# Gated linear attention block with squared-ReLU MLP and final normalization

A Trainium2 kernel in Tile, and a series of changes to it. Each change is traced through the code, then its result is given.

The kernel takes 256 tokens of width 2048 through gated linear attention with four heads, a squared-ReLU MLP with 8192 hidden units, and a final normalization. Weights land by DMA in `raw` tiles, ScalarE and VectorE split them into F32R high and low halves, and TensorE adds three product terms per block into PSUM. The MLP runs as two generators, `up` and `down`, over 8 rounds; `up` goes `LEAD` = 18 steps ahead, and then one `next(steps, None)` is taken for each `yield` of `down`. Where `by_sums` is true, a `down` step uses seven block products of forms made by `form_sums` and weights combined by `weight_sums`; for the keys in `MADE_DOWN` those weight sums are formed early by `jobs` and kept in the DRAM tiles `made`. The framework derives semaphores and slot releases from the accesses, and `tc.issue_after` fixes order within one engine.

## The inputs

The reference program's inputs, by name, type and shape:

~~~text
x: float32 [1, 256, 2048]
gla_norm: float32 [1, 2048]
gla_w_in: float32 [1, 2048, 6160]
gla_w_gate_up: float32 [1, 16, 1024]
gla_b_gate: float32 [1, 1024]
gla_o_norm: float32 [1, 512]
gla_w_out: float32 [1, 2048, 2048]
s5_norm: float32 [0, 2048]
s5_w_in: float32 [0, 2048, 1024]
s5_lam_re: float32 [0, 64, 64]
s5_lam_im: float32 [0, 64, 64]
s5_log_dt: float32 [0, 64]
s5_b_re: float32 [0, 64, 64, 16]
s5_b_im: float32 [0, 64, 64, 16]
s5_c_re: float32 [0, 64, 16, 64]
s5_c_im: float32 [0, 64, 16, 64]
s5_d: float32 [0, 1024]
s5_w_out: float32 [0, 1024, 4096]
mlp_norm: float32 [1, 2048]
mlp_w_up: float32 [1, 2048, 8192]
mlp_w_down: float32 [1, 8192, 2048]
final_norm: float32 [2048]
~~~

## The kernel

This version passes the check below. Parts that the changes do not touch are left out, as marked.

~~~python
from collections import deque
from contextlib import ExitStack, contextmanager
import concourse.bass as bass
import concourse.tile as tile
from concourse import mybir
from concourse._compat import with_exitstack
from concourse.masks import make_identity
F32 = mybir.dt.float32
F32R = mybir.dt.float32r
AF = mybir.ActivationFunctionType
ALU = mybir.AluOpType
P = 128
T = 256
NT = T // P
D = 2048
KT = D // P
HEADS = 4
DK = 256
DV = 512
KEYW = HEADS * DK
RANK = 16
CHUNK = 64
GATE_TEMP = 16.0
HID = 8192
EPS = 1e-6
G = 1024
GT = 512
WMAX = G + RANK
SLOT = 1088
WRAP = 16
ROW = 320
CUT = 12
OFF = 48
EVEN = (5, 6)
MR = 2 * GT
ROUNDS = HID // MR
WARM = 8
FINE = 3
@with_exitstack
def tile_gla_mlp(ctx, tc, x, xt, cols, w_vg, w_in, w_gate, w_out, w_up, w_down, final_norm, out):
    nc = tc.nc
    const = ctx.enter_context(tc.tile_pool(name="const", bufs=1))
    big = ctx.enter_context(tc.tile_pool(name="big", bufs=2))
    mid = ctx.enter_context(tc.tile_pool(name="mid", bufs=1))
    wpool = ctx.enter_context(tc.tile_pool(name="wpool", bufs=5))
    tmp = ctx.enter_context(tc.tile_pool(name="tmp", bufs=2))
    st = ctx.enter_context(tc.tile_pool(name="st", bufs=3))
    psum = ctx.enter_context(tc.tile_pool(name="psum", bufs=1, space=bass.MemoryType.PSUM))
    dram = ctx.enter_context(tc.tile_pool(name="dram", bufs=1, space=bass.MemoryType.DRAM))
    acc_free, aux_free = deque(range(6)), deque([6, 7])
    def psum_bank(i, name="acc"):
        return psum.tile([P, 512], F32, tag=f"b{i}", name=name)
    def acc_banks(n):
        acc_free.rotate(-n)
        return [psum_bank(acc_free[k - n]) for k in range(n)]
    def aux_bank():
        aux_free.rotate(-1)
        return psum_bank(aux_free[-1], "aux")
    side, jobs = deque(), deque()
    def pump(n=1):
        with tc.issue_after(last_hi[0].ins), tc.issue_after(last_lo[0].ins):
            for _ in range(n):
                if side:
                    side.popleft()()
            if jobs:
                jobs.popleft()()
    def flush():
        while side:
            side.popleft()()
    last_mm, newest, ordered = [None], [None], [False]
    last_load, last_hi, last_lo, last_sum, last_end = [None], [None], [None], [None], [None]
    def copy_hi(to, raw):
        with ExitStack() as order:
            if last_end[0]:
                order.enter_context(tc.issue_after(last_end[0]))
            if ordered[0]:
                order.enter_context(tc.issue_after(last_hi[0].ins))
            last_hi[0] = nc.scalar.copy(to, raw)
    def slots():
        return [wpool.tile([P, SLOT], F32R, tag=i, name=i) for i in ("hi", "lo")]
    def parts(raw, n, to, pieces=None):
        hi, lo = to
        for s in (slice(*p) for p in pieces or [(0, n)]):
            copy_hi(hi[:, s], raw[:, s])
            with ExitStack() as order:
                if last_sum[0]:
                    order.enter_context(tc.issue_after(last_sum[0]))
                last_lo[0] = nc.vector.tensor_tensor(lo[:, s], raw[:, s], hi[:, s].bitcast(F32), op=ALU.subtract)
        return hi, lo
    n_raw = [None]
    def raw_tile():
        if n_raw[0] is not None:
            n_raw[0] += 1
            if n_raw[0] % 7 == 0:
                return wpool.tile([P, G], F32, tag="more", name="raw", bufs=1)
        return wpool.tile([P, WMAX], F32, tag="raw", name="raw", bufs=6)
    def weights(src, n, pieces=None, room=None, gap=None):
        to = room or slots()
        raw = raw_tile()
        loads, pieces = pieces or ([(0, n)], [(0, n)])
        for s in (slice(*p) for p in loads):
            dst = raw[:, s]
            if len(src.shape) == 3:
                dst = dst.rearrange("p (i c) -> p i c", i=2)
                with ExitStack() as order:
                    if n_raw[0] == 7:
                        order.enter_context(tc.issue_after(last_load[0].ins))
                    last_load[0] = nc.sync.dma_start(out=dst, in_=src)
                between = SLOT - OFF - 2 * GT if gap else 0
                to = [a[:, OFF - between : OFF + 2 * GT + between].rearrange("p (i c) -> p i c", i=2)[:, :, between:] for a in to]
                copy_hi(to[0], dst)
                with ExitStack() as order:
                    if last_sum[0]:
                        order.enter_context(tc.issue_after(last_sum[0]))
                    last_lo[0] = nc.vector.tensor_tensor(to[1], dst, to[0].bitcast(F32), op=ALU.subtract)
                return to
            else:
                last_load[0] = (nc.sync if last_load[0] else nc.scalar).dma_start(out=dst, in_=src[:, s])
        return parts(raw, n, to, pieces)
    def halves(o, x, w, first, last):
        n = w.shape[-1]
        for c in range(0, n, T) if n % T == 0 else (0,):
            m = slice(c, c + T) if n % T == 0 else slice(0, n)
            nc.tensor.matmul(o[:, m], x, w[:, m], start=first and c == 0, stop=last, skip_group_check=True)
    def natural(row, source, n, cuts, pumps=1, ahead=None, order=range(KT)):
        acc = acc_banks(NT * len(cuts))
        acc = [acc[t * len(cuts) : (t + 1) * len(cuts)] for t in range(NT)]
        for step, kt in enumerate(order):
            wh, wl = weights(source(kt), n, ahead and ahead(kt))
            terms = lambda t: [(row(kt, t)[x], (wh, wl)[y]) for x, y in ((0, 0), (0, 1), (1, 0))]
            if ahead and step == 0:
                for c, (lo, hi) in enumerate(cuts):
                    for i in (0, 2, 1):
                        for t in range(NT):
                            s, w = terms(t)[i]
                            halves(acc[t][c], s, w[:, lo:hi], i == 0, False)
            else:
                odd = [c for c, (lo, hi) in enumerate(cuts) if (hi - lo) % T]
                for group in ([c for c in range(len(cuts)) if c not in odd], odd):
                    for t in range(NT):
                        for i, (s, w) in enumerate(terms(t)):
# ... lines 142 to 147 left out
    def pair_of(w, kp, c0, even):
        return weights(w[2 * kp * P : 2 * (kp + 1) * P, c0 : c0 + GT].rearrange("(i p) c -> p i c", p=P), 2 * GT, gap=kp in even)
    def turned(row, w, c0, even=(0,), acc=None):
        acc = acc or acc_banks(GT // P // 2)
        for kp in range(KT // 2):
            wh, wl = pair_of(w, kp, c0, even)
            for i in range(2):
                kt = 2 * kp + i
                ah, al = row(kt)
                for j in range(GT // P):
                    s = slice(j * P, (j + 1) * P)
                    o = acc[j // 2][:, j % 2 * T : (j % 2 + 1) * T]
                    for n, (u, m) in enumerate(((wh, ah), (wh, al), (wl, ah))):
                        nc.tensor.matmul(
                            o, u[:, i, s], m, start=kt == 0 and n == 0 and j % 2 == 0,
                            stop=kt == KT - 1 and n == 2, skip_group_check=True,
                        )
                if kt < KT - 1:
                    pump()
        return acc
    def weight_sums(u):
        nc.vector.tensor_tensor(u[:, 2], u[:, 0], u[:, 2], op=ALU.subtract)
        return nc.vector.tensor_tensor(u[:, 1::2], u[:, 1::2], u[:, 2:3].to_broadcast([P, 2, T]), op=ALU.subtract)
    MADE_OUT = ()
    MADE_DOWN = ((1, 1), (1, 2), (1, 3))
    made = {}
    def make_sums(key, src):
        made[key] = dram.tile([2, P, G], F32, tag=f"made{len(made)}", name="made")
        raw, to = [], []
        def high():
            raw.append(raw_tile()[:, :G])
            with tc.issue_after(last_load[0].ins):
                last_load[0] = nc.sync.dma_start(out=raw[0].rearrange("p (i c) -> p i c", i=2), in_=src)
            u = raw[0].rearrange("p (f s) -> p f s", f=4)
            nc.vector.tensor_tensor(u[:, 0], u[:, 0], u[:, 1], op=ALU.add)
            weight_sums(u)
            to.extend(slots())
            nc.scalar.copy(to[0][:, :G], raw[0])
            nc.gpsimd.dma_start(out=made[key][0], in_=to[0][:, :G].bitcast(F32))
        def low():
            nc.vector.tensor_tensor(to[1][:, :G], raw[0], to[0][:, :G].bitcast(F32), op=ALU.subtract)
            nc.gpsimd.dma_start(out=made[key][1], in_=to[1][:, :G].bitcast(F32))
        return high, low
    def make_all():
        pair = lambda w, c0, g: w[c0 : c0 + 2 * P, g * GT : (g + 1) * GT].rearrange("(i p) c -> p i c", p=P)
        todo = [make_sums((None, g, kp), pair(w_out, 2 * kp * P, g)) for g, kp in MADE_OUT]
        todo += [make_sums((ROUNDS - 1, g, kp), pair(w_down, (ROUNDS - 1) * MR + 2 * kp * P, g)) for g, kp in MADE_DOWN]
        for high, low in todo:
            jobs.extend([high, low, lambda: None])
    HALF = [(0, 512), (512, 1024)]
    def even_at(a, b):
        order = [kt for kt in range(KT) if kt not in EVEN]
        order.insert(a, EVEN[0])
        order.insert(b, EVEN[1])
        return order
    def rows(w, c0, n=G, r0=0):
        return lambda kt: w[r0 + kt * P : r0 + (kt + 1) * P, c0 : c0 + n]
    colt = const.tile([P, 44], F32, name="colt")
    nc.scalar.dma_start(out=colt, in_=cols)
    g1 = lambda kt: colt[:, kt : kt + 1]
    g2 = lambda kt: colt[:, KT + kt : KT + kt + 1]
    go = lambda i: colt[:, 2 * KT + i : 2 * KT + i + 1]
    bg = lambda i: colt[:, 2 * KT + 4 + i : 2 * KT + 5 + i]
    ones = const.tile([P, P], F32, name="ones")
    nc.vector.memset(ones, 1.0)
    warm = aux_bank()
    for _ in range(WARM):
        nc.tensor.matmul(warm[:, :P], ones, ones, start=True, stop=True)
    one = const.tile([P, 1], F32, name="one")
    nc.scalar.copy(one, ones[:, :1])
    ident = const.tile([P, P], F32, name="ident")
    make_identity(nc, ident)
    mhalf = const.tile([P, 33], F32, name="mhalf")[:, :1]
    nc.gpsimd.memset(mhalf, -0.5)
    zz = big.tile([P, 2, 8, T], F32, tag="C", name="zz")
    kab = big.tile([P, 2, 8, T], F32, tag="C", name="kab")
    xs = [
        [
            big.tile([P, n * ROW + 64], F32R, tag=k + i, name="x" + k, bufs=1)[:, OFF : OFF + n * ROW].rearrange("p (k t) -> p k t", t=ROW)
# ... lines 227 to 230 left out
    def x_row(kt, lo, hi):
        return [a[:, kt - CUT * (kt >= CUT), lo:hi] for a in xs[kt >= CUT]]
    stream_x = lambda kt: x_row(kt, WRAP, WRAP + T)
    xe_gt = mid.tile([P, 4 * T], F32R, tag="ee", name="xe_gt")
    xe = xe_gt[:, : 2 * T].rearrange("p (i k s) -> p i k s", i=2, k=2)
    def plain_x(kt, t):
        return x_row(kt, t * P, (t + 1) * P)
    def row_x(kt, t):
        if kt in EVEN and t == 0:
            return [xe[:, i, EVEN.index(kt)] for i in range(2)]
        return plain_x(kt, t)
    def wrap_input(part, lo, hi):
        h, l = (a[:, lo:hi] for a in xs[part])
        nc.scalar.copy(h[:, :, T : T + WRAP], h[:, :, :WRAP].bitcast(F32))
        nc.vector.tensor_copy(l[:, :, T : T + WRAP], l[:, :, :WRAP].bitcast(F32))
    def from_bank(dst, bank):
        b = bank.rearrange("p (i t) -> p i t", i=2)
        nc.scalar.copy(dst[:, :, WRAP:T], b[:, :, : T - WRAP])
        nc.vector.tensor_copy(dst[:, :, :WRAP], b[:, :, T - WRAP :])
# ... lines 250 to 254 left out
    def input_tile(kt):
        if kt in x_loads:
            s = slice(x_done[0], x_loads[kt])
            with ExitStack() as order:
                if kt >= 7:
                    order.enter_context(tc.issue_after(last_load[0].ins))
                nc.sync.dma_start(out=xr[:, s, :], in_=xv[:, s, :])
            x_done[0] = x_loads[kt]
        with ExitStack() as order:
# ... lines 264 to 279 left out
    h = const.tile([P, NT, D], F32, name="h")
    GR = 64 + RANK
    wgu = mid.tile([GR, KEYW], F32, tag="db", name="wgu")
    wgs = mid.tile([GR, KEYW + 64], F32R, tag="qt", name="wgs")[:, OFF : OFF + KEYW]
    r1 = const.tile([P, NT], F32, name="r1")
    r1k = const.tile([P, NT], F32, name="r1k")
    def clear_gate():
        nc.gpsimd.memset(wgu, 0.0)
        nc.gpsimd.memset(gn, 0.0)
    def load_h(t, half):
        c = slice(half * G, (half + 1) * G)
        with tc.issue_after(last_load[0].ins):
            nc.sync.dma_start(out=h[:, t, c], in_=x[t * P : (t + 1) * P, c])
    def load_gate():
        for p in (0, 32, 64):
            with tc.issue_after(last_load[0].ins):
                nc.sync.dma_start(out=wgu[p : p + RANK, :], in_=w_gate)
    ms1 = st.tile([P, NT], F32, name="ms1")
    def rsqrt(dst, ms):
        nc.gpsimd.tensor_tensor(dst, ms, mhalf, op=ALU.pow)
    def token_ssq(t):
        nc.scalar.activation(
            kab[:, 0].rearrange("p b c -> p (b c)"), h[:, t, :], AF.Square,
            accum_out=ms1[:, t : t + 1],
        )
    def token_rsqrt():
        nc.vector.tensor_scalar(ms1, ms1, 1.0 / D, EPS, op0=ALU.mult, op1=ALU.add)
        for t in range(NT):
            rsqrt(r1[:, t : t + 1], ms1[:, t : t + 1])
        nc.vector.tensor_scalar(r1k, r1, DK ** -0.5, None, op0=ALU.mult)
    def split_gate():
        nc.scalar.copy(wgs, wgu)
        nc.vector.tensor_tensor(wgs[64:GR, :], wgu[64:GR, :], wgs[64:GR, :].bitcast(F32), op=ALU.subtract)
# ... lines 313 to 316 left out
    vh = big.tile([P, NT, D], F32R, tag="B", name="vh")
    vl = big.tile([P, NT, D], F32R, tag="B", name="vl")
    gn = tmp.tile([P, NT, GR], F32, tag="t512", name="gn", bufs=1)
    def put_v(bank, n, t, c0):
        nc.scalar.activation(vh[:, t, c0 : c0 + n], bank[:, :n], AF.Copy, scale=r1[:, t : t + 1])
        nc.vector.scalar_tensor_tensor(
            vl[:, t, c0 : c0 + n], bank[:, :n], r1[:, t : t + 1],
            vh[:, t, c0 : c0 + n].bitcast(F32), op0=ALU.mult, op1=ALU.subtract,
        )
# ... lines 326 to 336 left out
    dq = const.tile([P, 8, 2], F32, name="dq")
# ... lines 338 to 341 left out
    def turn_gate():
        b = acc_banks(1)[0]
        for t in range(NT):
            nc.tensor.transpose(b[:GR, t * P : (t + 1) * P], gn[:, t, :], ident)
        nc.scalar.copy(gt, b[:GR, :T])
        m = slice(32, 32 + RANK)
        nc.vector.tensor_tensor(gt[m, :], b[m, :T], gt[m, :].bitcast(F32), op=ALU.subtract)
# ... lines 349 to 359 left out
    def part(i):
        return slice(i * KEYW, (i + 1) * KEYW), slice(4 * i, 4 * i + 4)
    def gate_exp():
        nc.scalar.activation(z0, z0, AF.Exp, scale=-1.0)
    def gate_ln():
        nc.scalar.activation(z0, z0, AF.Ln, bias=1.0)
    def gate_log(i):
        o, _ = part(i)
        nc.vector.tensor_tensor(z1[:, o], z1[:, o], z0[:, o], op=ALU.subtract)
    def gate_scan(c):
        for lo, hi, before in ((0, P, 0.0), (T - CHUNK, T, 0.0), (P, T - CHUNK, zz[:, 0, c, T - 1 :])):
            nc.vector.tensor_tensor_scan(
                zz[:, 0, c, lo:hi], ones[:, : hi - lo], zz[:, 1, c, lo:hi], before, op0=ALU.mult, op1=ALU.add
            )
    def gate_spans(i):
        _, c = part(i)
        end = z0c[:, c, 1:3, CHUNK - 1 :].to_broadcast([P, 4, 2, P])
        nc.vector.tensor_tensor(z1v[:, c], end, z0v[:, c], op=ALU.subtract)
    def gate_spans_even():
        nonlocal db
        db = mid.tile([P, 8, 2, CHUNK], F32, tag="db", name="db")
        end = z0c[:, :, 0::3, CHUNK - 1 :].to_broadcast([P, 8, 2, CHUNK])
        nc.vector.tensor_tensor(db, end, z0c[:, :, 0::3, :], op=ALU.subtract)
    def gate_decays():
        nc.scalar.activation(z1, z1, AF.Exp, scale=1.0 / GATE_TEMP)
    def gate_decays_even():
        nc.scalar.activation(db, db, AF.Exp, scale=1.0 / GATE_TEMP)
        nc.scalar.activation(dq, z0v[:, :, 1, CHUNK - 1 :: CHUNK], AF.Exp, scale=1.0 / GATE_TEMP)
# ... lines 388 to 396 left out
    def decay_k(c):
        kc = kab[:, 0, c].rearrange("p (b s) -> p b s", b=4)
        kb = kab[:, 1, c, :P].rearrange("p (b s) -> p b s", b=2)
        nc.vector.tensor_tensor(kb, kc[:, 0::3], db[:, c], op=ALU.mult)
        nc.vector.tensor_tensor(kab[:, 0, c], kab[:, 0, c], zz[:, 1, c], op=ALU.mult)
# ... lines 402 to 407 left out
    QW = T + 3 * CHUNK
    qt = mid.tile([P, 8, QW], F32, tag="qt", name="qt")
# ... lines 410 to 423 left out
    at = big.tile([P, 2, HEADS, 3 * P + 64], F32R, tag="C", name="at")
    ath, atl = ([at[:, i, hd, OFF : OFF + 3 * P] for hd in range(HEADS)] for i in range(2))
    def scores(hd, banks=None):
        ba, bb = banks or (aux_bank(), aux_bank())
        c0 = 2 * hd
        def mm(o, k, q):
            for c in range(2):
                nc.tensor.matmul(o, kab[:, k[0], c0 + c, k[1] : k[1] + P], q(qt[:, c0 + c]), start=c == 0, stop=c == 1)
# ... lines 432 to 434 left out
        a_h, a_l = ath[hd], atl[hd]
        first, last = slice(0, CHUNK), slice(CHUNK, P)
        for t, parts, b, src, dst, n in (
            (0, slice(0, P), ba, CHUNK, CHUNK, 3 * CHUNK),
            (0, first, bb, P, 0, CHUNK),
            (1, slice(0, P), bb, 0, T, CHUNK),
            (1, last, bb, T - CHUNK, T + CHUNK, CHUNK),
        ):
            o = slice(dst, dst + n)
            nc.scalar.activation(a_h[parts, o], b[parts, src : src + n], AF.Copy, scale=r1[parts, t : t + 1])
            nc.vector.scalar_tensor_tensor(
                a_l[parts, o], b[parts, src : src + n], r1[parts, t : t + 1], a_h[parts, o].bitcast(F32),
                op0=ALU.mult, op1=ALU.subtract,
            )
        for a in (a_h, a_l):
            nc.gpsimd.memset(a[last, :CHUNK].bitcast(F32), 0.0)
            nc.gpsimd.memset(a[first, T + CHUNK :].bitcast(F32), 0.0)
    def two_scores(hd):
        spare = [psum_bank(i, "aux") for i in list(acc_free)[:2]]
        scores(hd)
        scores(hd + 1, spare)
    side.extend([nothing] * 4 + [lambda: two_scores(0), nothing, lambda: two_scores(2)])
    make_all()
    acc = natural(row_x, rows(w_in, 3 * KEYW), G, HALF, order=even_at(9, 11))
# ... lines 459 to 462 left out
    on = big.tile([P, NT, D], F32, tag="C", name="on")
    def attend(hd, t):
        o = aux_bank()
        blocks = [(0, 0)] if t == 0 else [(0, P), (1, T)]
        vs = slice(hd * DV, (hd + 1) * DV)
        n = 0
        for src, lo in blocks:
            a_h, a_l = (a[hd][:, lo : lo + P] for a in (ath, atl))
            for s, v in ((a_h, vh), (a_h, vl), (a_l, vh)):
                halves(o, s, v[:, src, vs], n == 0, n == 3 * len(blocks) - 1)
                n += 1
        ss = st.tile([P, 1], F32, tag="oss", name="oss")
        sq = tmp.tile([P, DV], F32, tag="t512", name="sq", bufs=1)
        nc.scalar.activation(sq, o, AF.Square, scale=r1k[:, t : t + 1], accum_out=ss)
        nc.vector.tensor_scalar(ss, ss, 1.0 / DV, EPS, op0=ALU.mult, op1=ALU.add)
        rs = st.tile([P, 1], F32, tag="ors", name="ors")
        rsqrt(rs, ss)
        nc.vector.tensor_scalar(on[:, t, vs], o, r1k[:, t : t + 1], rs, op0=ALU.mult, op1=ALU.mult)
    side.extend([lambda: None] + [lambda hd=hd, t=t: attend(hd, t) for hd in range(HEADS) for t in range(NT)])
    oth = otl = None
    some = mid.tile([P, 7, 512], F32, tag="qt", name="some")
    def gate_out(acc, c0):
        for c in range(2):
            for t in range(NT):
                lo = c0 + 512 * c
                s = some[:, 2 * c + t]
                nc.scalar.activation(s, acc[t][c], AF.Silu, scale=r1[:, t : t + 1])
                nc.vector.tensor_tensor(on[:, t, lo : lo + 512], on[:, t, lo : lo + 512], s, op=ALU.mult)
    S3, S2, S1, S4, A12, A11, A22, A21 = range(8)
    def form_sums(f, tt):
        tt(f[:, S3], f[:, A21], f[:, A11], ALU.subtract)
        tt(f[:, S2 : S1 + 1], f[:, A22 : A22 + 1].to_broadcast([P, 2, P]), f[:, 0::7], ALU.add)
        tt(f[:, S4], f[:, A12], f[:, S2], ALU.subtract)
    FORMED = (0, 1, 7)
    in_forms = lambda a: a.rearrange("p (f s) -> p f s", f=8)
    raw_forms = [in_forms(some[:, 4:6].rearrange("p a b -> p (a b)")), in_forms(mid.tile([P, G], F32, tag="db", name="form"))]
    def turn_pair(kp, bank, gain, to):
        raw_form = raw_forms[kp == 1]
        for i in range(2):
            s = bank[:, i * T : (i + 1) * T].rearrange("p (t s) -> p t s", t=NT)
            nc.scalar.activation(raw_form[:, A12 + 1 - i :: 2], s, AF.Copy, scale=gain(2 * kp + i))
        form_sums(raw_form, lambda o, x, y, op: nc.vector.tensor_tensor(o, x, y, op=op))
        nc.scalar.copy(to[0], raw_form)
        nc.vector.tensor_tensor(to[1], raw_form, to[0].bitcast(F32), op=ALU.subtract)
    def turn(src, row, gain, q, forms_of=None, banks=None):
        bs = banks or [aux_bank(), aux_bank()]
        for i in range(4):
            kt, b, o = 4 * q + i, bs[i // 2], i % 2 * T
            for t in range(NT):
                newest[0] = nc.tensor.matmul(
                    b[:, o + t * P : o + (t + 1) * P], src[:, t, kt * P : (kt + 1) * P], ident, is_transpose=True,
                    start=i % 2 == t == 0, stop=i % 2 == t == 1, skip_group_check=True,
                ).ins
        for kp in (2 * q, 2 * q + 1):
            if forms_of and kp in FORMED:
                turn_pair(kp, bs[kp - 2 * q], gain, forms_of(kp))
                continue
            for kt in (2 * kp, 2 * kp + 1):
# ... lines 521 to 524 left out
                nc.scalar.activation(dh, s, AF.Copy, scale=gain(kt))
                nc.vector.scalar_tensor_tensor(dl, s, gain(kt), dh.bitcast(F32), op0=ALU.mult, op1=ALU.subtract)
    once_x = lambda kt, t: (plain_x if kt == EVEN[1] else row_x)(kt, t)
    acc = natural(once_x, rows(w_in, 4 * KEYW), G, HALF, order=even_at(0, 6))
    flush()
    gate_out(acc, 0)
    oth, otl = (big.tile([P, KT * T + 192], F32R, tag="B", name="ot" + i) for i in "hl")
    of_pairs = big.tile([P, 4 * G + 64], F32R, tag="C", name="of")[:, OFF:-16].rearrange("p (b i f s) -> p b i f s", b=2, i=2, f=8)
    BOTH = (4, 5)
    def forms_o(kp):
        if kp < 2:
            return [of_pairs[:, kp, i] for i in range(2)]
        return [a[:, OFF : OFF + G].rearrange("p (f s) -> p f s", f=8) for a in (oth, otl)]
    def place_o(kt):
        e = BOTH[0]
        if kt in BOTH:
            return e * T + 64 + (kt - e) * (T + 64), P + OFF
        return kt * T + (OFF if kt < e else OFF + 128), P
    def row_o(kt, t):
        if kt // 2 in FORMED:
            return [a[:, (A11, A21)[t] - kt % 2] for a in forms_o(kt // 2)]
        o, d = place_o(kt)
        return [a[:, o + t * d : o + t * d + P] for a in (oth, otl)]
    def turned_o(kt):
        o, d = place_o(kt)
        return [a[:, o : o + 2 * d].rearrange("p (t s) -> p t s", t=NT)[:, :, :P] for a in (oth, otl)]
    gain_o = lambda kt: go(kt % 4)
    def turns(src, row, gain, q0):
        return [f for q in (q0, q0 + 1) for f in (nothing, lambda q=q: turn(src, row, gain, q))]
    two = lambda a: a.rearrange("p (f s) -> p f s", f=2)
    out_banks = {}
    def begin_out(g):
        for t in range(NT):
            out_banks[g, t] = bank = psum_bank(out_ids[2 * (g % 2) + t])
            nc.scalar.copy(bank, h[:, t, g * GT : (g + 1) * GT])
    def spare_out(g):
        return [psum_bank(out_ids[2 * (1 - g % 2) + t], "aux") for t in range(NT)]
# ... lines 562 to 571 left out
    hs = const.tile([P, NT, 4], F32, name="hs")
    GROUPS = D // GT
    comb = some[:, 0:3].rearrange("p a b -> p (a b)").rearrange("p (f s) -> p f s", f=6)
    @contextmanager
    def then_mm():
        with ExitStack() as order:
            if last_mm[0]:
                order.enter_context(tc.issue_after(last_mm[0]))
            yield
        last_mm[0] = newest[0]
    def out_group(g, order, summed, between):
# ... lines 583 to 587 left out
        block = lambda i, n=1: slice(i * T, (i + n) * T)
        def product(bank, o, a, w, n, last=False):
            for x in a[: 2 - n]:
                for d in range(0, w.shape[-1], T):
# ... lines 592 to 595 left out
                    begun.add(bank.name)
        def products(these, w, last=False):
            with then_mm():
                for n in range(2):
                    for bank, o, a, c in these:
                        product(bank, o, a, w[n][:, c], n, last and n == 1)
        for step, kp in enumerate(order):
# ... lines 603 to 631 left out
            if by:
                def pending(u=raw, at=at, final=kp == [k for k in order if k in summed][-1]):
                    to = slots()
                    for a in range(2):
                        copy_hi(*(x.rearrange("p (f s) -> p f s", f=4)[:, a::2] for x in (to[0][:, :G], u)))
                    with tc.issue_after(last_lo[0].ins):
                        last_lo[0] = tt(to[1][:, :G], u, to[0][:, :G].bitcast(F32), op=ALU.subtract)
                    products([
                        (p57, 0, at(S1), block(0)), (p16, T, at(S2), block(2)),
                        (p57, T, at(S3), block(1)), (banks[1], T, at(A22), block(3)),
                    ], to, final)
                    if final:
                        nc.scalar.copy(comb[:, 1:3], two(p16))
                        nc.scalar.copy(comb[:, 0:4:3], two(p57))
                        tt(comb[:, 2], comb[:, 1], comb[:, 2], op=ALU.add)
                        tt(comb[:, 0], comb[:, 0], comb[:, 2], op=ALU.subtract)
                        tt(comb[:, 4], comb[:, 0], comb[:, 3], op=ALU.subtract)
                        tt(comb[:, 5], comb[:, 2], comb[:, 3], op=ALU.add)
        for t in range(NT):
            o = h[:, t, g * GT : (g + 1) * GT].rearrange("p (f s) -> p f s", f=2)
            tt(o, two(banks[t]), comb[:, 4 * t : 4 * t + 2], op=ALU.add)
    def ssq_h(g):
        for t in range(NT):
            sq = tmp.tile([P, GT], F32, tag="t512", name="sq", bufs=1)
            nc.scalar.activation(sq, h[:, t, g * GT : (g + 1) * GT], AF.Square, accum_out=hs[:, t, g : g + 1])
    ORDER = (3, 0, 2, 1, 4, 7, 5, 6)
# ... lines 658 to 663 left out
    hth, htl = (big.tile([P, KT, T], F32R, tag="A" + i, name="h" + i, bufs=1) for i in "hl")
    turned_h = lambda kt: [a[:, kt, :].rearrange("p (t s) -> p t s", t=NT) for a in (hth, htl)]
    for g in range(1, GROUPS):
        out_group(g, ORDER, FORMED, {
            1: lambda: turn(h, turned_h, g2, g - 1), 4: lambda: ssq_h(g - 1),
            **({3: lambda: begin_out(g + 1)} if g + 1 < GROUPS else {}),
        })
    sums = [big.tile([P, 4, T], F32, tag="E" + i, name="sums", bufs=1) for i in "hl"]
    sums += [mid.tile([P, 4, T], F32, tag=i, name="sums") for i in ("db", "ee")]
    r2 = const.tile([P, NT], F32, name="r2")
    def scale2():
        ssq_h(GROUPS - 1)
        ms2 = st.tile([P, NT], F32, name="ms2")
        nc.vector.reduce_sum(ms2, hs, axis=mybir.AxisListType.X)
        nc.vector.tensor_scalar(ms2, ms2, 1.0 / D, EPS, op0=ALU.mult, op1=ALU.add)
        for t in range(NT):
            rsqrt(r2[:, t : t + 1], ms2[:, t : t + 1])
    def scale2_diagonals():
        for t in range(NT):
            nc.vector.tensor_scalar(free_work[:, t * P : (t + 1) * P], ident, r2[:, t : t + 1], None, op0=ALU.mult)
    def last_turn():
        b = psum_bank(others[-1], "row")
        with then_mm():
            for t in range(NT):
                c = slice(t * P, (t + 1) * P)
                newest[0] = nc.tensor.matmul(b[:, c], ones, free_work[:, c], start=True, stop=True).ins
        with then_mm():
            turn(h, turned_h, g2, 3)
        nc.scalar.copy(r2row, b[:, :T])
    side.extend([nothing] * 3 + [scale2, nothing, scale2_diagonals] + [nothing] * 2 + [last_turn])
    KP = MR // P // 2
    work = mid.tile([P, 2 * G + T], F32, tag="qt", name="work")
    form, free_work, r2row = (work[:, slice(*c)] for c in ((0, G), (G, 2 * G), (2 * G, 2 * G + T)))
    acts = [[None] * (KP // 2) for _ in range(ROUNDS)]
    def order_of(m):
        return range(GROUPS)[:: 1 if m % 2 else -1]
    def by_sums(m, g, kp):
        if m == ROUNDS - 1:
            return (g, kp) in ((0, 2), (0, 3), (1, 1), (1, 2), (1, 3))
        return m < ROUNDS - 2 or g != order_of(m)[-1] or kp == 1
    LEAD = KT + 2
    UPS = ROUNDS * MR // GT * KT // 2
    firsts, others = list(acc_free)[:2], list(acc_free)[2:]
    free = deque([*firsts, *aux_free, *others])
    def matmul(o, x, w, first, last):
        newest[0] = nc.tensor.matmul(o, x, w, start=first, stop=last, skip_group_check=True).ins
    def up():
        ended = deque()
        n_steps = [0]
        def piece():
            if ended:
                with tc.issue_after(last_lo[0].ins), tc.issue_after(last_hi[0].ins):
                    ended.popleft()()
                if n_steps[0] == UPS:
                    last_end[0], last_sum[0] = (i or j for i, j in zip(newest_form, (last_end[0], last_sum[0])))
        for m in range(ROUNDS):
            for q in range(MR // GT):
                taken = [free.popleft() for _ in range(2)]
                acc = [psum_bank(i, "up") for i in taken]
                even = ((4,), (0,))[q] if m == 0 else (6,) if (m, q) in ((ROUNDS // 2 - 1, 0), (ROUNDS - 1, 1)) else ()
                for kp in range(KT // 2):
                    yield from up_step(acc, m * MR + q * GT, kp, even)
# ... lines 726 to 728 left out
                if m == 0:
                    flush()
                ended.extend(ends(m, q, acc, taken))
        while ended:
            yield
            piece()
            yield
    def up_step(acc, c0, kp, even):
# ... lines 737 to 746 left out
        for i in range(2):
            with then_mm():
                products(i, 0)
            if 2 * kp + i < KT - 1:
                pump()
        yield
        with then_mm():
            for i in (1, 0) if kp in even else (0, 1):
                products(i, 1)
    newest_form = [None, None]
    def on_act(i):
        newest_form[0] = i.ins
    def on_vector(i):
        newest_form[1] = i.ins
    def ends(m, q, acc, taken):
        act = big.tile([P, 4 * G + 64], F32R, tag="BC"[q], name="act")[:, OFF:-16]
        acts[m][q] = act = act.rearrange("p (b i f s) -> p b i f s", b=2, i=2, f=8)
        normal = []
        def start():
            normal.extend(normalized(acc[b], free_work[:, b * 2 * T : (b + 1) * 2 * T]) for b in range(2))
            free.extend(taken)
        make = lambda b: forms(m, 2 * q + b, normal[b])
# ... lines 769 to 774 left out
    def normalized(bank, s):
        s = s.rearrange("p (i t) -> p i t", i=2)
        on_vector(nc.vector.scalar_tensor_tensor(
            s, bank.rearrange("p (i t) -> p i t", i=2), 0.0, r2row.unsqueeze(1).to_broadcast([P, 2, T]),
            op0=ALU.max, op1=ALU.mult,
        ))
        return s
    form = form.rearrange("p (f s) -> p f s", f=8)
    ways_of = lambda m, kp: {by_sums(m, g, kp) for g in range(GROUPS)}
    def forms(m, kp, s):
        f = form
        on_act(nc.scalar.activation(
            f[:, A12:].rearrange("p (t i) s -> p i t s", t=2), s.rearrange("p i (t s) -> p i t s", t=2), AF.Square
        ))
        if True in ways_of(m, kp):
            form_sums(f, lambda o, x, y, op: on_vector(nc.vector.tensor_tensor(o, x, y, op=op)))
# ... lines 791 to 797 left out
    def stationary(m, kp, f):
        return [acts[m][kp // 2][:, kp % 2, i, f] for i in range(2)]
# ... lines 800 to 802 left out
    def copy_end(to, src):
        with tc.issue_after(last_hi[0].ins), ExitStack() as order:
            if last_end[0]:
                order.enter_context(tc.issue_after(last_end[0]))
            last_end[0] = nc.scalar.copy(to, src).ins
    def going_on(bank, src):
        copy_end(bank, src)
        used.add(bank.name)
        return bank
    P16, B32, P57, BX4 = range(4)
    def home(k, g):
        if k in (P16, P57):
            return sums[g][:, 1:3] if k == P16 else sums[g][:, 0::3]
        return h[:, k // 2, g * GT : (g + 1) * GT].rearrange("p (f s) -> p f s", f=2)
# ... lines 817 to 825 left out
    def last_banks(t, cs=slice(0, 2)):
        for lo, hi in cuts[t][cs]:
            acc[t].append(going_on(psum_bank(free.popleft())[:, : hi - lo], h[:, t, G + lo : G + hi]))
    def settle(*ks):
        for k in ks:
            late.pop(k, lambda: None)()
    def down(passes):
# ... lines 833 to 836 left out
        for n, (m, g) in enumerate(passes):
# ... lines 838 to 847 left out
            for kp in range(KP):
# ... lines 849 to 851 left out
                ready = made.get((m, g, kp))
                def products(n, these, w, banks=banks, last=last):
                    with then_mm():
                        for k, o, a, c in these:
# ... lines 856 to 866 left out
                if ready is not None:
                    last_load[0] = nc.sync.dma_start(out=raw[:, T:GT], in_=src[:, 0, T:])
                    last_load[0] = nc.sync.dma_start(out=raw[:, GT:], in_=src[:, 1])
                    if not rooms:
                        for i in "hl":
                            rooms.extend(big.tile([P, 2, 2, G], F32R, tag="A" + i, name="pre", bufs=1).rearrange("p b i c -> b p i c"))
# ... lines 873 to 883 left out
                if fresh and quick and kp < 2:
                    pass
                elif fresh and kp == 0:
                    banks.update({k: begin(k, g) for k in (B32, BX4)})
                elif fresh and kp == first:
                    settle(P16)
                    banks[P16] = begin(P16, g)
                elif fresh and kp > first and P57 not in banks:
                    settle(P57)
                    banks[P57] = begin(P57, g)
                at = lambda f, m=m, kp=kp: stationary(m, kp, f)
                block = lambda i, n=1: slice(i * T, (i + n) * T)
                if by_parts:
                    these = (P16, 0, at(A11), block(1)), (B32, T, at(A12), block(3)), (B32, 0, at(S4), block(2))
                    u = raw.rearrange("p (f s) -> p f s", f=4)
                    if not ready:
                        with tc.issue_after(last_lo[0].ins):
                            last_sum[0] = weight_sums(u).ins
                else:
                    these = [
                        (k, 0, at(f[i]), block(2 * i, 2))
                        for i in range(2) for k, f in ((B32, (A11, A12)), (BX4, (A21, A22)))
                    ]
                for part in range(2):
                    products(part, these, w)
                if pending:
                    for _ in pending:
                        pass
                    pending = None
                yield
                if fresh and kp == first and not quick and not alone:
                    settle(P57)
                    banks[P57] = begin(P57, g)
                ahead_of = passes[n + 1] if last and n + 1 < len(passes) else None
                def of_sums(u=raw, products=products, at=at, kp=kp, banks=banks, quick=fresh and quick, g=g, then=ahead_of, to=ready):
                    nonlocal ahead
                    copied = not to
                    to = to or slots()
                    if quick and kp < 2:
                        settle((B32, P16)[kp])
                        if kp == 0:
                            banks[P57] = begin(P57, g)
                    if then and by_sums(*then, 0):
                        ahead = {k: begin(k, then[1]) for k in (B32, P16)}
                    for a in range(2 * copied):
                        copy_hi(*(x.rearrange("p (f s) -> p f s", f=4)[:, a::2] for x in (to[0][:, :G], u)))
                    if quick and kp == 0:
                        settle(P57)
                        banks[BX4] = begin(BX4, g)
                    elif quick and kp == 1:
                        settle(BX4)
                    if copied:
                        with tc.issue_after(last_lo[0].ins):
                            last_lo[0] = nc.vector.tensor_tensor(to[1][:, :G], u, to[0][:, :G].bitcast(F32), op=ALU.subtract)
                    early = (P57, 0, at(S1), block(0)), (P16, T, at(S2), block(2))
                    late = (P57, T, at(S3), block(1)), (BX4, T, at(A22), block(3))
                    products(0, early, to)
                    yield
                    products(0, late, to)
                    products(1, (*early, *late), to)
                if by_parts:
                    if alone:
                        pending = of_sums()
                        if last and n + 1 == len(passes):
                            for _ in pending:
                                pass
                    else:
                        rest = of_sums()
                        next(rest)
                yield
                if by_parts and not alone:
                    next(rest, None)
                units += 1
                if last:
                    if n + 1 < len(passes):
                        m1, g1 = passes[n + 1]
                        assert by_sums(m1, g1, 0) == bool(ahead)
                    else:
                        last_banks(0)
                if fresh and kp == first + alone and not quick:
                    settle(B32, BX4)
            if ends:
                def end(k, i, bank, g=g):
                    copy_end(home(k, g), two(bank))
                    free.append(i)
                late.update({k: lambda k=k, end=end, of=banks[k]: end(k, *of) for k in range(4)})
                begun.add(g)
                if m == ROUNDS - 1 or m == ROUNDS - 2 and g > 1:
                    late[BX4] = lambda f=late[BX4], g=g: (f(), side.extend(combine(g)))
    def combine(g):
        e = sums[g]
        tt = lambda o, x, y, op: lambda: nc.vector.tensor_tensor(e[:, o], e[:, x], e[:, y], op=op)
        def put(t):
            hv = h[:, t, g * GT : (g + 1) * GT].rearrange("p (i s) -> p i s", i=2)
            nc.vector.tensor_tensor(hv, hv, e[:, :2], op=ALU.add)
        return [
            tt(2, 1, 2, ALU.add), tt(0, 0, 2, ALU.subtract), lambda: put(0),
            tt(1, 2, 3, ALU.add), tt(0, 0, 3, ALU.subtract), lambda: put(1),
        ]
    passes = [(m, g) for m in range(ROUNDS) for g in order_of(m) if m < ROUNDS - 1 or g < 2]
    n_raw[0] = 0
    steps = up()
    for _ in range(2 * LEAD):
        next(steps)
    for _ in down(passes):
        next(steps, None)
    fb = mid.tile([P, D], F32, tag="qt", name="fb")
    nc.scalar.dma_start(out=fb, in_=final_norm.unsqueeze(0).to_broadcast([P, D]))
    hf = big.tile([P, NT, D], F32, tag="Ah", name="hf", bufs=1)
    fs = const.tile([P, NT, 6], F32, name="fs")
    n_fs = [0] * NT
    def square(t, src):
        n = src.shape[-1]
        sq = tmp.tile([P, 512], F32, tag="t512", name="sqf", bufs=1)
        nc.scalar.activation(sq[:, :n], src, AF.Square, accum_out=fs[:, t, n_fs[t] : n_fs[t] + 1])
        n_fs[t] += 1
    def times_gain(t, src, lo):
        n = src.shape[-1]
        nc.vector.tensor_tensor(hf[:, t, lo : lo + n], src, fb[:, lo : lo + n], op=ALU.mult)
    def finish(t, lo, n):
        src = h[:, t, lo : lo + n]
        square(t, src)
        times_gain(t, src, lo)
    KL = MR // P
    LAST, ROOM = 6, 2
    room = big.tile([P, 2, ROOM, G], F32R, tag="Al", name="room", bufs=1)
    def last_step(kt, w, t, c):
        lo, hi = cuts[t][c]
        a = stationary(ROUNDS - 1, kt // 2, (A11, A21)[t] - kt % 2)
        for i, (x, y) in enumerate(((0, 0), (0, 1), (1, 0))):
            halves(acc[t][c], a[x], w[y][:, lo:hi], False, kt == KL - 1 and i == 2)
# ... lines 1015 to 1038 left out
    for t in range(NT):
        for c, (lo, hi) in enumerate(cuts[t]):
# ... lines 1041 to 1047 left out
            some = st.tile([P, 1], F32, tag="some", name="some")
# ... lines 1049 to 1051 left out
            sf = st.tile([P, 1], F32, tag="sf", name="sf")
# ... lines 1053 to 1055 left out
        rf = st.tile([P, 1], F32, tag="rf", name="rf")
# ... lines 1057 to 1064 left out
def kernel(**inputs):
# ... lines 1066 to 1070 left out
    def of(name):
        return _np.asarray(inputs[name])
# ... lines 1073 to 1090 left out
    for name, a in given.items():
        a = _np.ascontiguousarray(a)
        arrays[f"in_{name}"] = a
        args.append(nc.dram_tensor(f"in_{name}", a.shape, _mybir.dt.from_np(a.dtype), kind="ExternalInput").ap())
    args.append(nc.dram_tensor("out_0", (T, D), _mybir.dt.float32, kind="ExternalOutput").ap())
# ... lines 1096 to 1100 left out
~~~

## The check

Each version is built for the chip and then run in the instruction-level simulator with its race detector on. The run must end, and the outputs must be finite and agree with the reference within bounds. A version can fail by a data race (a PSUM bank conflict among them), a semaphore race, a deadlock, NaN or inf, wrong values, a read of memory that it has not written, or a refusal by the build. The simulator fills memory that was never written with NaN and refuses most reads of bytes that still belong to an earlier tile. Tile gives a tile its slot at its first write; tiles of one tag take their slots in the order in which the code first writes them, while other ready work may be reordered; a deadlock over slots is found when the kernel is built.

## Change 1, to the kernel above

~~~diff
--- before.py
+++ after.py
@@ -169,7 +169,7 @@
         nc.vector.tensor_tensor(u[:, 2], u[:, 0], u[:, 2], op=ALU.subtract)
         return nc.vector.tensor_tensor(u[:, 1::2], u[:, 1::2], u[:, 2:3].to_broadcast([P, 2, T]), op=ALU.subtract)
     MADE_OUT = ()
-    MADE_DOWN = ((1, 1), (1, 2), (1, 3))
+    MADE_DOWN = ((0, 1), (1, 1), (1, 2), (1, 3))
     made = {}
     def make_sums(key, src):
         made[key] = dram.tile([2, P, G], F32, tag=f"made{len(made)}", name="made")
~~~

The change adds the pair `(0, 1)` to `MADE_DOWN`, so a fourth set of `w_down` sums is formed ahead and stored in a `made` DRAM tile. Two things are to be checked: whether every block of `raw` and `w` that `products` reads for that key is loaded, given what `by_sums` returns for it, and whether the added `jobs` entries are all run by `pump` before `down` reads `made`.

For `(0, 1)` of the last round, `by_sums` tests `(g, kp) in ((0, 2), (0, 3), (1, 1), (1, 2), (1, 3))` and returns False, while `made.get((m, g, kp))` now returns a tile. The `if ready is not None:` branch fills `raw` by two DMAs only: `raw[:, T:GT]`, columns 256 to 511, and `raw[:, GT:]`, columns 512 to 1023. Columns 0 to 255 get no write, since a summed step takes `block(0)` from `made`.

The plain list, however, takes `block(2 * i, 2)`, which for `i = 0` is columns 0 to 511, for both `B32` and `BX4`. Splitting this step's weights therefore reads 256 columns that this `raw` never wrote. The slots of `raw_tile` have been reused since the first round, so those bytes still belong to an earlier `raw`. The simulator refuses the read; a chip would multiply stale weights.

The jobs do finish: four keys give 12 entries, and the `natural` call that follows `make_all()` calls `pump` 15 times, one job each, long before `down` begins.

Verdict: it reads memory that it has not written, or goes out of bounds.

Result: the version read memory that it had not written, or went out of bounds.

~~~text
RuntimeError: Attempt to read data for sbuf tensor raw_13223 (id: 1456) accessed memory that's potentially conflicting with
  - raw_12980 (line 96, id: 1432)
~~~

## Change 2, to the kernel above

This one passes the check and is taken as given; a later change starts from it.

~~~diff
--- before.py
+++ after.py
@@ -699,7 +699,7 @@
         return range(GROUPS)[:: 1 if m % 2 else -1]
     def by_sums(m, g, kp):
         if m == ROUNDS - 1:
-            return (g, kp) in ((0, 2), (0, 3), (1, 1), (1, 2), (1, 3))
+            return (g, kp) in ((0, 1), (0, 2), (0, 3), (1, 1), (1, 2), (1, 3))
         return m < ROUNDS - 2 or g != order_of(m)[-1] or kp == 1
     LEAD = KT + 2
     UPS = ROUNDS * MR // GT * KT // 2
~~~

## Change 3, on top of change 2

~~~diff
--- before.py
+++ after.py
@@ -34,7 +34,7 @@
 EVEN = (5, 6)
 MR = 2 * GT
 ROUNDS = HID // MR
-WARM = 8
+WARM = 7
 FINE = 3
 @with_exitstack
 def tile_gla_mlp(ctx, tc, x, xt, cols, w_vg, w_in, w_gate, w_out, w_up, w_down, final_norm, out):
@@ -169,15 +169,16 @@
         nc.vector.tensor_tensor(u[:, 2], u[:, 0], u[:, 2], op=ALU.subtract)
         return nc.vector.tensor_tensor(u[:, 1::2], u[:, 1::2], u[:, 2:3].to_broadcast([P, 2, T]), op=ALU.subtract)
     MADE_OUT = ()
-    MADE_DOWN = ((1, 1), (1, 2), (1, 3))
+    MADE_DOWN = ((0, 1), (1, 1), (1, 2), (1, 3))
     made = {}
     def make_sums(key, src):
         made[key] = dram.tile([2, P, G], F32, tag=f"made{len(made)}", name="made")
         raw, to = [], []
+        def load():
+            raw.append(wpool.tile([P, G], F32, tag="more", name="raw", bufs=1))
+            for i in range(2):
+                nc.gpsimd.dma_start(out=raw[0][:, i * GT : (i + 1) * GT], in_=src[:, i])
         def high():
-            raw.append(raw_tile()[:, :G])
-            with tc.issue_after(last_load[0].ins):
-                last_load[0] = nc.sync.dma_start(out=raw[0].rearrange("p (i c) -> p i c", i=2), in_=src)
             u = raw[0].rearrange("p (f s) -> p f s", f=4)
             nc.vector.tensor_tensor(u[:, 0], u[:, 0], u[:, 1], op=ALU.add)
             weight_sums(u)
@@ -187,13 +188,17 @@
         def low():
             nc.vector.tensor_tensor(to[1][:, :G], raw[0], to[0][:, :G].bitcast(F32), op=ALU.subtract)
             nc.gpsimd.dma_start(out=made[key][1], in_=to[1][:, :G].bitcast(F32))
-        return high, low
+        return load, high, low
     def make_all():
         pair = lambda w, c0, g: w[c0 : c0 + 2 * P, g * GT : (g + 1) * GT].rearrange("(i p) c -> p i c", p=P)
         todo = [make_sums((None, g, kp), pair(w_out, 2 * kp * P, g)) for g, kp in MADE_OUT]
         todo += [make_sums((ROUNDS - 1, g, kp), pair(w_down, (ROUNDS - 1) * MR + 2 * kp * P, g)) for g, kp in MADE_DOWN]
-        for high, low in todo:
-            jobs.extend([high, low, lambda: None])
+        for load, high, low in todo:
+            if jobs:
+                jobs[-1] = lambda then=load, first=jobs[-1]: (first(), then())
+            else:
+                jobs.append(load)
+            jobs.extend([lambda: None, high, low])
     HALF = [(0, 512), (512, 1024)]
     def even_at(a, b):
         order = [kt for kt in range(KT) if kt not in EVEN]
@@ -944,9 +949,6 @@
                 if by_parts:
                     if alone:
                         pending = of_sums()
-                        if last and n + 1 == len(passes):
-                            for _ in pending:
-                                pass
                     else:
                         rest = of_sums()
                         next(rest)
~~~

The change drops one warm-up matmul, adds `(0, 1)` to `MADE_DOWN`, moves the `make_sums` loads into `load` jobs on the GpSimd queue, and removes the final draining of `pending`. Two things are to be checked: whether no `of_sums` generator is left unfinished in `pending` when `down` ends, and whether the single `more` slot is released by `low` before each next tile of that tag is written.

`order_of(7)` counts upward and `passes` keeps `g < 2`, so the last pass is `(7, 1)`, and its last step, `kp` 3, is summed. `up` has 128 steps, 18 taken ahead, so 110 steps of `down` use them up; this pass starts after 116 and takes the `alone` branch. That branch now holds only `pending = of_sums()`. `of_sums` contains `yield`, so the call builds a generator and runs none of its body. The line `for _ in pending:` belongs to the following step, and there is none: after `kp` 3 `down` fills `late` and ends.

Four products of `kp` 3 are thus never issued: `S1` and `S3` into `P57`, `S2` into `P16`, `A22` into `BX4`. Their partners with `A11`, `A12` and `S4` were issued, so `combine(1)` adds sums that do not match into columns 512 to 1023 of `h`. All of it is finite, so only the values are wrong.

The `more` slot is safe: each next `load` is wrapped behind the previous `low`, which is the last reader of `raw[0]`.

Verdict: it gives wrong values.

Result: the version gave wrong values.

~~~text
output 0 (1, 256, 2048): relative error 9.995e-02 (under 2e-2 is asked for); farthest at (0, 83, 581): -17.881446838378906 for -8.396227836608887
~~~

## Change 4, to the kernel above

~~~diff
--- before.py
+++ after.py
@@ -34,7 +34,7 @@
 EVEN = (5, 6)
 MR = 2 * GT
 ROUNDS = HID // MR
-WARM = 8
+WARM = 7
 FINE = 3
 @with_exitstack
 def tile_gla_mlp(ctx, tc, x, xt, cols, w_vg, w_in, w_gate, w_out, w_up, w_down, final_norm, out):
~~~

The change lowers `WARM` from 8 to 7, so one fewer matmul of `ones` by `ones` is issued into `warm` at the start. Two things are to be checked: whether no later instruction reads a value that the `warm` matmuls leave behind, and whether the next tile in that PSUM bank starts its accumulation without relying on written-bits that those matmuls set.

`warm` comes from one call of `aux_bank()`, made whatever `WARM` is, so `aux_free` turns equally and the tile lies in bank 6. Each trip of the loop issues the same `nc.tensor.matmul(warm[:, :P], ones, ones, start=True, stop=True)`. With 128 rows of ones every output element is 128.0, and `start=True` overwrites instead of adding. Seven trips leave 128 columns of 128.0, the same bytes as eight trips. `one` is copied from `ones`, not from `warm`. Any reader of that bank finds the same data.

The Trainium skill's PSUM page says that a first matmul clears the bits of the whole bank over the quadrants it writes, then sets those of its own columns. The output covers 128 partitions, four quadrants, so each trip ends with columns 0 to 127 set and 128 to 511 clear. The next tile of `b6` inherits the same bits after seven trips as after eight. With `bufs=1` it gets the slot only after the matmuls into `warm`, however many they are. What differs is one matmul fewer on TensorE at the start.

Verdict: it passes the check.

Result: the version passed the check.
